# A change to a kernel

A Trainium2 kernel in Tile for eight cores. Each change is traced through the code before it is run; then its result is given, and at the end why.

## The reference

~~~python
import jax, jax.numpy as jnp
from jax import lax
import numpy as np
D_MODEL = 1024
BATCH = 1
SEQ = 2048
DEPTH = 1
POOL_WINDOWS = (2, 4, 8, 16)
POOL_GROUPS = len(POOL_WINDOWS)
POOL_GROUP_DIM = D_MODEL // 8
POOL_WIDTH = POOL_GROUPS * POOL_GROUP_DIM
HGRN_HEAD_DIM = 128
HGRN_HEADS = D_MODEL // HGRN_HEAD_DIM
HGRN_WIDTH = HGRN_HEADS * HGRN_HEAD_DIM
CHUNK = 64
NORM_EPS = 1e-6
IN_SIZES = (POOL_WIDTH, POOL_WIDTH, HGRN_WIDTH, HGRN_WIDTH, HGRN_WIDTH, HGRN_WIDTH, D_MODEL, D_MODEL)
IN_WIDTH = sum(IN_SIZES)
kernel_name = "hybrid_pool_hgrn2_gated_block"
def rms_norm(x, g):
    xf = x.astype(jnp.float32)
    y = xf * lax.rsqrt(jnp.mean(xf * xf, axis=-1, keepdims=True) + NORM_EPS)
    return (y * g.astype(jnp.float32)).astype(x.dtype)
def multiscale_pool(u):
    b, s, _ = u.shape
    uf = u.astype(jnp.float32)
    csum = lax.cumsum(uf, axis=1)
    pos = jnp.arange(s, dtype=jnp.float32) + 1.0
    outs = []
    for gi, w in enumerate(POOL_WINDOWS):
        sl = slice(gi * POOL_GROUP_DIM, (gi + 1) * POOL_GROUP_DIM)
        cg = csum[:, :, sl]
        prev = jnp.pad(cg, ((0, 0), (w, 0), (0, 0)))[:, :s]
        count = jnp.minimum(pos, float(w))[None, :, None]
        outs.append((cg - prev) / count - uf[:, :, sl])
    return jnp.stack(outs, axis=2)
def _hgrn2_chunk_step(state, inp):
    q, k, v, logf = inp
    cum = jnp.cumsum(logf, axis=2)
    o_inter = jnp.einsum('bhtk,bhkv->bhtv', q * jnp.exp(cum), state)
    c = q.shape[2]
    causal = jnp.tril(jnp.ones((c, c), dtype=bool))[:, :, None]
    diff = cum[:, :, :, None, :] - cum[:, :, None, :, :]
    decay = jnp.where(causal, jnp.exp(jnp.minimum(diff, 0.0)), 0.0)
    scores = jnp.sum(q[:, :, :, None, :] * k[:, :, None, :, :] * decay, axis=-1)
    o = o_inter + jnp.einsum('bhts,bhsv->bhtv', scores, v)
    last = cum[:, :, -1:, :]
    new_state = (jnp.exp(last[:, :, 0, :])[..., None] * state
                 + jnp.einsum('bhsk,bhsv->bhkv', k * jnp.exp(last - cum), v))
    return new_state, o
def hgrn2(q, k, v, logf):
    b, s, h, dk = q.shape
    n = s // CHUNK
    def to_chunks(t):
        return t.reshape(b, n, CHUNK, h, t.shape[-1]).transpose(1, 0, 3, 2, 4)
    state0 = jnp.zeros((b, h, dk, v.shape[-1]), jnp.float32)
    _, o = lax.scan(_hgrn2_chunk_step, state0,
                    (to_chunks(q), to_chunks(k), to_chunks(v), to_chunks(logf)))
    return o.transpose(1, 0, 3, 2, 4).reshape(b, s, h, v.shape[-1])
def setup_float32(seed: int = 0) -> dict:
    key = jax.random.key(0)
    ks = jax.random.split(key, 16)
    L, D = DEPTH, D_MODEL
    nrm = jax.random.normal
    return {
        "x": nrm(ks[0], (BATCH, SEQ, D), jnp.float32),
        "c": nrm(ks[1], (BATCH, D), jnp.float32),
        "w_ada": nrm(ks[2], (L, D, 3 * D), jnp.float32) * (0.5 * D ** -0.5),
        "b_ada": nrm(ks[3], (L, 3 * D), jnp.float32) * 0.02,
        "g_pre": 1.0 + 0.02 * nrm(ks[4], (L, D), jnp.float32),
        "g_post": 1.0 + 0.02 * nrm(ks[5], (L, D), jnp.float32),
        "w_in": nrm(ks[6], (L, D, IN_WIDTH), jnp.float32) * D ** -0.5,
        "pool_w": nrm(ks[7], (L, POOL_GROUPS, POOL_GROUP_DIM, POOL_GROUP_DIM), jnp.float32) * POOL_GROUP_DIM ** -0.5,
        "pool_scale": 1.0 + 0.02 * nrm(ks[8], (L, POOL_WIDTH), jnp.float32),
        "lb_logits": nrm(ks[9], (L, HGRN_WIDTH), jnp.float32),
        "hgrn_norm_g": 1.0 + 0.02 * nrm(ks[10], (L, HGRN_HEAD_DIM), jnp.float32),
        "w_pool_o": nrm(ks[11], (L, POOL_WIDTH, D), jnp.float32) * POOL_WIDTH ** -0.5,
        "w_hgrn_o": nrm(ks[12], (L, HGRN_WIDTH, D), jnp.float32) * HGRN_WIDTH ** -0.5,
        "w_out": nrm(ks[13], (L, D, D), jnp.float32) * D ** -0.5,
    }
def reference_float32(x, c, w_ada, b_ada, g_pre, g_post, w_in, pool_w, pool_scale, lb_logits,
              hgrn_norm_g, w_pool_o, w_hgrn_o, w_out):
    b, s, d = x.shape
    p = jax.nn.softmax(lb_logits.astype(jnp.float32), axis=0)
    lower_bounds = jnp.cumsum(p, axis=0) - p[0:1]
    split_idx = np.cumsum(IN_SIZES)[:-1].tolist()
    c_act = jax.nn.silu(c)
    for l in range(DEPTH):
        ada = c_act @ w_ada[l] + b_ada[l]
        shift, scale, gate = jnp.split(ada[:, None, :], 3, axis=-1)
        h = rms_norm(x, g_pre[l]) * (1.0 + scale) + shift
        (pv, pg, hq, hf, hi, hg, mg_pool, mg_hgrn) = jnp.split(h @ w_in[l], split_idx, axis=-1)
        pooled = multiscale_pool(pv)
        pooled = jnp.einsum('bsgc,gcd->bsgd', pooled, pool_w[l].astype(jnp.float32))
        pooled = pooled.reshape(b, s, POOL_WIDTH) * pool_scale[l]
        branch_a = (pooled.astype(x.dtype) * jax.nn.silu(pg)) @ w_pool_o[l]
        shp = (b, s, HGRN_HEADS, HGRN_HEAD_DIM)
        lb = jnp.clip(lower_bounds[l], 0.0, 1.0).reshape(HGRN_HEADS, HGRN_HEAD_DIM)
        zf = hf.astype(jnp.float32).reshape(shp)
        f = lb + (1.0 - lb) * jax.nn.sigmoid(zf)
        logf = jnp.log(jnp.maximum(f, 1e-30))
        k = 1.0 - f
        q = jax.nn.silu(hq.astype(jnp.float32)).reshape(shp)
        v = hi.astype(jnp.float32).reshape(shp)
        o = hgrn2(q, k, v, logf)
        o = rms_norm(o, hgrn_norm_g[l]).astype(x.dtype).reshape(b, s, HGRN_WIDTH)
        branch_b = (o * jax.nn.silu(hg)) @ w_hgrn_o[l]
        merged = jax.nn.sigmoid(mg_pool) * branch_a + jax.nn.sigmoid(mg_hgrn) * branch_b
        y = merged @ w_out[l]
        x = x + gate * rms_norm(y, g_post[l])
    return x
_drawn_inputs = setup_float32
def setup_float32(seed=0):
    import zlib
    import numpy as np
    out = dict(_drawn_inputs(seed))
    spreads = {}
    factors = {'g_pre': 6.838, 'g_post': 22.411, 'pool_scale': 26.62, 'hgrn_norm_g': 64.0}
    for name, (base, spread) in spreads.items():
        noise = np.random.default_rng([zlib.crc32(name.encode()), seed]).standard_normal(out[name].shape)
        drawn = base * np.exp(spread * noise) if base else spread * noise
        out[name] = __import__('jax').numpy.asarray(drawn.astype(out[name].dtype))
    for name, factor in factors.items():
        out[name] = (out[name] * factor).astype(out[name].dtype)
    return out
def setup_inputs():
    return {k: jnp.asarray(v).astype(jnp.bfloat16) for k, v in setup_float32(0).items()}
def reference(**inputs):
    out = reference_float32(**{k: v.astype(jnp.float32) for k, v in inputs.items()})
    return jax.tree.map(lambda v: v.astype(jnp.bfloat16), out)
~~~

## The kernel

This version passes the check below. Parts that the changes do not touch are left out, as marked.

~~~python
import ml_dtypes
import numpy as np
import concourse.bass as bass
from concourse import mybir
from concourse.libnrt import PhysicalAddress, get_dma_mask_from_physical, logical_to_physical_core_id
BF = mybir.dt.bfloat16
F32 = mybir.dt.float32
U8 = mybir.dt.uint8
ACT = mybir.ActivationFunctionType
OP = mybir.AluOpType
NCORE = 8
D = 1024
KT = 8
P = 128
HALF = 1024
HALO = 16
EPS = 1e-6
WINDOWS = (2, 4, 8, 16)
MASKED = (1, 2, 4, 8)
def input_shard_spec():
    m = ("core_a", "core_b", "hbm")
    return {"w_ada": (None, m, None), "c": (None, m)}
def _level_masks():
    out = np.zeros((P, len(MASKED), 8, 64), np.uint8)
    s = np.arange(P)[:, None]
    r = np.arange(64)[None, :]
    for i, b in enumerate(MASKED):
        t = (r // b) * 2 * b + b + r % b
        m = (s // (2 * b) == t // (2 * b)) & (s % (2 * b) < b)
        out[:, i, :, :] = m[:, None, :]
    return out.reshape(P, -1)
def _same_token(m, dtype):
    i = np.arange(P)
    return (i[:, None] % m == i[None, :] % m).astype(dtype)
def _core_table():
    tab = np.zeros((NCORE, 4 * HALO + 2), np.float32)
    for r in range(NCORE):
        pos = r * P + np.arange(HALO) + 1.0
        for g, w in enumerate(WINDOWS):
            tab[r, g * HALO : (g + 1) * HALO] = 1.0 / np.minimum(pos, w)
        tab[r, 64] = 0.0 if r == 0 else 1.0
        tab[r, 65] = 1.0
    return tab
def kernel(tc, ins, outs):
    nc = tc.nc
    V, S, G, T = nc.vector, nc.scalar, nc.gpsimd, nc.tensor
# ... lines 47 to 54 left out
    with contextlib.ExitStack() as es:
        cst = es.enter_context(tc.sbuf_pool(name="cst", bufs=1))
        wp = es.enter_context(tc.sbuf_pool(name="wp", bufs=1))
        hp = es.enter_context(tc.sbuf_pool(name="hp", bufs=1))
        wk = es.enter_context(tc.sbuf_pool(name="wk", bufs=2))
# ... lines 60 to 62 left out
        po = es.enter_context(tc.psum_pool(name="po", bufs=1))
        hand = {mybir.EngineType.PE, mybir.EngineType.SP, mybir.EngineType.Activation}
        start = contextlib.ExitStack()
        start.enter_context(tc.manual_schedule(engines=hand | {mybir.EngineType.Pool, mybir.EngineType.DVE}))
        x = ins["x"]
        w_in = ins["w_in"]
        xo = cst.tile([P, 2, D], BF, name="xo")
        xh = cst.tile([2 * HALO, D], BF, name="xh")
        crow = cst.tile([1, P], BF, name="crow")
        rows = cst.tile([48, P], BF, name="rows")
        ident = cst.tile([P, P], BF, name="ident")
        masks = cst.tile([P, 4, 512], U8, name="masks")
        tab = cst.tile([P, 66], F32, name="tab")
        mhalf = cst.tile([P, 8], F32, name="mhalf")
        epsb = cst.tile([P, 1], F32, name="epsb")
        pair = cst.tile([P, P], BF, name="pair")
        quad = cst.tile([P, P], F32, name="quad")
        gp4 = cst.tile([P, 256], BF, name="gp4")
        gp2 = cst.tile([P, 512], BF, name="gp2")
        wada = wp.tile([P, 3 * D], BF, name="wada", tag="w8", bufs=6)
        wh = wp.tile([P, KT, 4, P], BF, name="wh")
        wmg = [wp.tile([P, KT, 512], BF, name=f"wmg{i}", tag="w8", bufs=6) for i in range(4)]
        wpv = wp.tile([P, KT, 512], BF, name="wpv", tag="w8", bufs=6)
        wpg = wp.tile([P, KT, 512], BF, name="wpg", tag="w8", bufs=6)
        poolw = wp.tile([P, 4, P], BF, name="poolw")
        wpo = wp.tile([P, 4, D], BF, name="wpo", tag="w8", bufs=6)
        hall = [hp.tile([P, NCORE, KT, P], BF, name=f"hall{h}", tag="h16", bufs=2) for h in range(2)]
        dma = nc.sync.dma_start
        gdma = nc.gpsimd.dma_start
        def after(inst, on):
            tc.add_manual_dep(
                inst.ins,
                on.ins.name,
                mybir.DependencyInfo(mybir.DependencyClass.Sync, mybir.DependencyReason.DATA),
                reason="load order",
            )
            return inst
        def wcols(lo, n):
            return w_in[0, :, lo : lo + n].rearrange("(k p) n -> p k n", p=P)
        def load_wh(j, lo=0, hi=KT):
            src = w_in[0, lo * P : hi * P, bass.ds(pid * P + 1024 * (j + 1), P)]
            return dma(out=wh[:, lo:hi, j, :], in_=src.rearrange("(k p) n -> p k n", p=P))
        nc.scalar.dma_start(out=ident[:], in_=ident_d[:, :])
        dma(out=crow[:], in_=ins["c"][:, :])
        for i in range(2):
            dma(out=wada[:, i * D : (i + 1) * D], in_=ins["w_ada"][0, :, i * D : (i + 1) * D])
        dma(out=xo[:, 0, :], in_=x[0, bass.ds(pid * P, P), :])
        dma(out=xo[:, 1, :], in_=x[0, bass.ds(pid * P + HALF, P), :])
        dma(out=xh[0:HALO, :], in_=x[0, bass.ds((pid * P + 2 * HALF - HALO) % (2 * HALF), HALO), :])
        dma(out=xh[HALO:, :], in_=x[0, bass.ds(pid * P + HALF - HALO, HALO), :])
        load_wh(1, 0, 4)
        G.memset(mhalf[:], -0.5)
# ... lines 115 to 118 left out
        gdma(out=rows[20:21, :], in_=ins["hgrn_norm_g"][:, :])
        gdma(out=rows[21:45, :], in_=ins["b_ada"].rearrange("a (k p) -> (a k) p", p=P))
        ada_own = [cst.tile([P, n], F32, name=f"ada_own{n}") for n in (16, 8)]
        adac = [cst.tile([P, NCORE, n], F32, name=f"adac{n}") for n in (16, 8)]
        hts2 = hp.tile([P, 2, KT, P], BF, name="hts2")
        hts = [hts2[:, h] for h in range(2)]
        hpl = hp.tile([P, KT, 2 * P + 2 * HALO], BF, name="hpl")
        hth = hpl[:, :, 2 * P :]
        og = [hp.tile([P, NCORE, P], BF, name=f"og{h}") for h in range(2)]
        ogr = [hp.tile([P, NCORE, P], BF, name=f"ogr{h}") for h in range(2)]
        ces = contextlib.ExitStack()
        coll = ces.enter_context(
            tc.collective(
                replica_groups=[list(range(NCORE))],
                shared_outs=[adac[0][:], adac[1][:], hall[0][:], hall[1][:], ogr[0][:], ogr[1][:]],
                sems=8,
            )
        )
        sem = coll.sems
        srcs = [xo[:, 0, :], xo[:, 1, :], xh[:]]
        ss = cst.tile([P, 4], F32, name="ss")
        rs = cst.tile([P, 3], F32, name="rs")
        xp = {}
        def square(i):
            n = P if i < 2 else 2 * HALO
            sq = wk.tile([P, D], BF, name="sq", tag="tmp", bufs=4)
            if i == 0:
                S.activation(sq[:, 0:512], srcs[0][:, 0:512], ACT.Square, scale=1.0 / 32, accum_out=ss[:, 0:1])
                V.tensor_tensor_reduce(
                    sq[:, 512:], srcs[0][:, 512:], srcs[0][:, 512:], 1.0 / D, 0.0, OP.mult, OP.add, accum_out=ss[:, 3:4]
                )
                return
            S.activation(sq[0:n, :], srcs[i], ACT.Square, scale=1.0 / 32, accum_out=ss[0:n, i : i + 1])
        def rstd(i):
            if i == 0:
                V.scalar_tensor_tensor(rs[:, 0:1], ss[:, 0:1], EPS, ss[:, 3:4], OP.add, OP.add)
            else:
                V.tensor_scalar_add(rs[:, i : i + 1], ss[:, i : i + 1], EPS)
            G.tensor_tensor(rs[:, i : i + 1], rs[:, i : i + 1], mhalf[:, 0:1], OP.pow)
        dg = {}
        def diag(i):
            n = P if i < 2 else 2 * HALO
            dg[i] = cst.tile([P, 2, n], BF, name=f"dg{i}")
            V.tensor_scalar(dg[i][0:n, 0, :], ident[0:n, 0:n], rs[0:n, i : i + 1], None, OP.mult)
            V.scalar_tensor_tensor(dg[i][0:n, 1, :], ident[0:n, 0:n], rs[0:n, i : i + 1], dg[i][0:n, 0, :], OP.mult, OP.subtract)
        def normed(i):
            n = P if i < 2 else 2 * HALO
            groups = ((0, 1), (2, 3), (4, 6), (5, 7)) if i == 0 else ((0, 1, 4, 6), (2, 3, 5, 7))
            pools = (ptr, ptr, pmm, pmm) if i == 0 else (psc, psc) if i == 1 else (ptr, ptr)
            tags = {id(ptr): "tr", id(pmm): "mm", id(psc): "sc"}
            for p0 in range(0, len(groups), 2):
                ts = [pools[p0 + q].tile([P, 4, n], F32, name="xp", tag=tags[id(pools[p0 + q])]) for q in range(2)]
                for q in range(2):
                    for m, k in enumerate(groups[p0 + q]):
                        xp[i, k] = ts[q][:, m, :]
                        for e in range(2):
                            T.matmul(xp[i, k], srcs[i][0:n, k * P : (k + 1) * P], dg[i][0:n, e, :], start=e == 0, stop=e == 1)
        def modulate(i, ks):
            dst = hts[i] if i < 2 else hth
            for k in ks:
                src = xp[i, k]
                if k in (2, 3, 5, 7):
                    S.activation(dst[:, k, :], src, ACT.Identity, bias=sh[:, k : k + 1], scale=am[:, k : k + 1])
                else:
                    V.tensor_scalar(dst[:, k, :], src, am[:, k : k + 1], sh[:, k : k + 1], OP.mult, OP.add)
        def spread(h, part, sg_):
            inc = coll.remote_dma_broadcast_einops(hall[h][:, :, part, :], hts[h][:, part, :], remote_sem=sg_, repeat="R p k f -> S p R k f")
            coll.wait_inc(sg_, inc, acquire=[hall[h][:, :, part, :]])
        wz = gp2
        V.memset(wz[:], 0.0)
        wt = po.tile([P, 512], F32, name="wt", tag="o")
        def spin(n, m=512):
            for _ in range(n):
                T.matmul(wt[:, 0:m], wz[:, 0:P], wz[:, 0:m], start=True, stop=True)
        V.memset(ss[:], 1.0)
        spin(5)
        ccp = ptr.tile([P, 2], BF, name="ccp", tag="tr")
        T.transpose(ccp[:, 0:1], crow[:], ident[0:1, 0:1])
        spin(3)
        spin(1, P)
        ccol = cst.tile([P, 1], F32, name="ccol")
        V.tensor_copy(ccol[:], ccp[:, 0:1])
        csig = cst.tile([P, 1], F32, name="csig")
        S.activation(csig[:], ccol[:], ACT.Sigmoid)
        cact = cst.tile([P, 1], BF, name="cact")
        V.tensor_mul(cact[:], ccol[:], csig[:])
        adap = psc.tile([P, 24], F32, name="adap", tag="sc")
        def ada_part(i, adap):
            lo, n = ((0, 16), (16, 8))[i]
            for j in range(lo, lo + n):
                T.matmul(adap[:, j : j + 1], wada[:, j * P : (j + 1) * P], cact[:], start=True, stop=True)
            return V.tensor_copy(ada_own[i][:], adap[:, lo : lo + n])
        def ada_share(i):
            inc = coll.remote_dma_broadcast_einops(adac[i][:], ada_own[i][:], remote_sem=sem[(0, 7)[i]], repeat="R p j -> S p R j")
            coll.wait_inc(sem[(0, 7)[i]], inc, acquire=[adac[i][:]])
        ada_done = ada_part(0, adap)
        ada_share(0)
        square(0)
        square(1)
        for i in range(2):
            after(dma(out=wmg[0][:, :, i * 256 : (i + 1) * 256], in_=wcols(5120 + 256 * i, 256)), ada_done)
        load_wh(1, 4, 8)
        colp = pmm.tile([P, 48], BF, name="colp", tag="mm")
        T.transpose(colp[:, 0:45], rows[0:45, :], ident[0:45, 0:45])
        cols = cst.tile([P, 48], F32, name="cols")
        gb1 = cst.tile([P, 8], F32, name="gb1")
        rstd(0)
        V.tensor_copy(cols[:, 0:45], colp[:, 0:45])
        V.scalar_tensor_tensor(gb1[:], cols[:, 29:37], 1.0, cols[:, 0:8], OP.add, OP.mult)
        spin(4)
        diag(0)
        normed(0)
        adaf = cst.tile([P, 24], F32, name="adaf")
        V.tensor_reduce(adaf[:, 0:16], adac[0][:].rearrange("p r j -> p j r"), op=OP.add, axis=mybir.AxisListType.X)
        am = cst.tile([P, 8], F32, name="am")
        sh = cst.tile([P, 8], F32, name="sh")
        V.tensor_mul(am[:], adaf[:, 8:16], cols[:, 0:8])
        V.tensor_add(am[:], am[:], gb1[:])
        V.tensor_add(sh[:], adaf[:, 0:8], cols[:, 21:29])
        rstd(1)
        modulate(0, range(0, 4))
        spread(0, slice(0, 4), sem[1])
        modulate(0, range(4, 6))
        spread(0, slice(4, 6), sem[5])
        modulate(0, range(6, 8))
        spread(0, slice(6, 8), sem[6])
        mark = cst.tile([P, 1], BF, name="mark")
        begun = V.tensor_copy(mark[:], hts[0][:, 7, 0:1])
        after(load_wh(0), begun)
        load_wh(2)
        load_wh(3)
        dma(out=wada[:, 2 * D :], in_=ins["w_ada"][0, :, 2 * D :])
        diag(1)
        gates = hp.tile([P, 16, 2, P], BF, name="gates")
        halves = {}
        def gate_half(h, ms):
            if ms[0] == 0:
                halves[h] = pmm.tile([P, 4, P], F32, name="mg", tag="mm")
            for i in ms:
                for k in range(KT):
                    T.matmul(halves[h][:, i, :], wmg[0][:, k, i * P : (i + 1) * P], hts[h][:, k, :], start=k == 0, stop=k == KT - 1)
            if ms[-1] == 3:
                S.activation(gates[:, 0:4, h, :], halves[h][:], ACT.Sigmoid)
        def gate_group(i, j):
            mg = pmm.tile([P, 2, 2, P], F32, name="mg", tag="mm")
            for m in range(2):
                for k in range(KT):
                    T.matmul(mg[:, m], wmg[i][:, k, (2 * j + m) * P : (2 * j + m + 1) * P], hts2[:, :, k, :], start=k == 0, stop=k == KT - 1)
            lo = 4 * i + 2 * j
            S.activation(gates[:, lo : lo + 2], mg[:], ACT.Sigmoid)
# ... lines 269 to 272 left out
        gate_half(0, range(2, 4))
        gate_half(1, range(4))
        rstd(2)
        diag(2)
        normed(2)
        modulate(2, range(8))
        dma(out=masks[:], in_=mask_d[:, :].rearrange("p (l n) -> p l n", l=4))
        dma(out=tab[:], in_=tab_d[bass.ds(pid, 1), :].partition_broadcast(P))
        hold = cst.tile([P, 1], BF, name="hold")
        for h in range(2):
            V.tensor_copy(hpl[:, :, h * P : (h + 1) * P], hts[h])
        held = G.tensor_copy(hold[:], hth[:, 0, 0:1])
        spread(1, slice(0, KT), sem[2])
        after(dma(out=wpv[:], in_=wcols(0, 512)), held)
        dma(out=wmg[1][:], in_=wcols(5632, 512))
# ... lines 288 to 295 left out
        gpb = cst.tile([P, D], BF, name="gpb")
        def gate_vector(gpr):
            for n in range(2):
                gpp = pmm.tile([P, 512], F32, name="gpp", tag="mm")
                for k in range(4):
                    T.matmul(gpp[:, k * P : (k + 1) * P], gpr[:, 4 * n + k, :], ident[:], start=True, stop=True)
                S.copy(gpb[:, n * 512 : (n + 1) * 512], gpp[:])
                S.copy(gp2[64 * n : 64 * n + 64, :], gpp[64 * n : 64 * n + 64, :])
        class Head:
            pass
        CL = 2
        def chunks(tl, n):
            return tl[:, n * 512 : (n + 1) * 512].rearrange("p (g t c) -> p g c t", t=P, c=CL)
        def by_group(ps):
            return ps[:].rearrange("p (g c) t -> p g c t", c=CL)
        def chunk(tl, cc):
            return tl[:].rearrange("p (g t c) -> p g t c", t=P, c=CL)[:, cc // CL, :, cc % CL]
        def head_tiles(h):
            s = Head()
            s.h = h
            s.zf = {}
            s.q0 = wk.tile([P, HALF], BF, name="q0")
            s.qs = wk.tile([P, HALF], BF, name="qs")
            s.ks = wk.tile([P, HALF], BF, name="ks")
            s.ff = wk.tile([P, HALF], F32, name="ff")
            s.fb = wk.tile([P, HALF], BF, name="fb")
            s.vt = wk.tile([P, 8, P], BF, name="vt")
            s.sg = wk.tile([P, 8, P], BF, name="sg")
            return s
        def zf_part(s, n, ks):
            if ks[0] == 0:
                s.zf[n] = pmm.tile([P, 4, P], F32, name="zf", tag="mm")
            for k in ks:
                T.matmul(s.zf[n][:], wh[:, k, 1, :], hall[s.h][:, 4 * n : 4 * n + 4, k, :], start=k == 0, stop=k == KT - 1)
        def zf_group(s, n, ks=range(KT)):
            zf_part(s, n, ks)
# ... lines 332 to 337 left out
            if n == 1:
# ... lines 339 to 341 left out
                while b <= P:
                    tv = s.tf[-1][:].rearrange("p (n two c) -> p n two c", two=2, c=CL)
                    tn = wk.tile([P, HALF // b], F32, name=f"t{b}", bufs=1)
                    G.tensor_tensor(tn[:].rearrange("p (n c) -> p n c", c=CL), tv[:, :, 0, :], tv[:, :, 1, :], OP.mult)
                    s.tf.append(tn)
                    b *= 2
        def zq_group(s, n):
            zq = pmm.tile([P, 4, P], F32, name="zq", tag="mm")
            for k in range(KT):
                T.matmul(zq[:], wh[:, k, 0, :], hall[s.h][:, 4 * n : 4 * n + 4, k, :], start=k == 0, stop=k == KT - 1)
            sgq = wk.tile([P, 4, P], F32, name="sgq", tag="tmp", bufs=4)
            S.activation(sgq[:], zq[:], ACT.Sigmoid)
            V.tensor_mul(chunks(s.q0, n), by_group(zq), by_group(sgq))
            if n == 1:
                V.tensor_mul(s.qs[:], s.q0[:], s.fb[:])
        def zv_group(s, c2):
            zv = pmm.tile([P, 2, 256], F32, name="zv", tag="mm")
            for j in range(2):
                for k in range(KT):
                    T.matmul(zv[:, j, :], hall[s.h][:, 2 * c2 + j, k, :], wh[:, k, 2:4, :], start=k == 0, stop=k == KT - 1)
            S.copy(s.vt[:, 2 * c2 : 2 * c2 + 2, :], zv[:, :, 0:P])
            sgg = wk.tile([P, 2, P], F32, name="sgg")
            S.activation(sgg[:], zv[:, :, P:], ACT.Sigmoid)
            zg = wk.tile([P, 2, P], F32, name="zg")
            S.copy(zg[:], zv[:, :, P:])
            G.tensor_mul(s.sg[:, 2 * c2 : 2 * c2 + 2, :], zg[:], sgg[:])
        carry = [None]
        def attention(s):
            h = s.h
            sc = wk.tile([P, 8, P], BF, name="sc")
            scf = sc[:].rearrange("p c t -> p (c t)")
            for n in range(2):
                p0 = psc.tile([P, 4, P], F32, name="p0", tag="sc")
                for c in range(4):
                    T.matmul(p0[:, c, :], chunk(s.ks, 4 * n + c), chunk(s.q0, 4 * n + c), start=True, stop=True)
                V.tensor_mul(sc[:, 4 * n : 4 * n + 4, :], p0[:], ident[:].unsqueeze(1).to_broadcast([P, 4, P]))
            yield
            b = 1
            li = 0
            while b <= 64:
                m = P // (2 * b)
                mm = m * 8 // CL
                pl = psc.tile([P, 8, 64], F32, name="pl", tag="sc")
                for c in range(8):
                    qv = chunk(s.qs, c).rearrange("p (n two b) -> p n two b", two=2, b=b)[:, :, 1, :]
                    T.matmul(pl[:, c, :], chunk(s.ks, c), qv, start=True, stop=True)
                if b < 64:
                    tb = wk.tile([P, HALF // (2 * b)], BF, name=f"tb{2 * b}", bufs=1)
# ... lines 390 to 396 left out
                if b <= 8:
                    dst = scf.rearrange("p (n two b) -> p n two b", two=2, b=b)[:, :, 1, :]
                    plv = pl[:].rearrange("p c (n b) -> p (c n) b", b=b)
                    V.copy_predicated(dst, masks[:, li, :].rearrange("p (n b) -> p n b", b=b), plv)
                else:
                    for i in range(m):
                        lo = 2 * b * i
                        S.copy(sc[lo : lo + b, :, lo + b : lo + 2 * b], pl[lo : lo + b, :, b * i : b * i + b])
                b *= 2
                li += 1
                yield
            kp = ptr.tile([P, 8, P], BF, name="kp", tag="tr")
            for c in range(8):
                T.transpose(kp[:, c, :], chunk(s.ks, c), ident[:])
            kt = wk.tile([P, 8, P], BF, name="kt", bufs=1)
            S.copy(kt[:], kp[:])
            yield
            sb = wk.tile([P, 8, P], BF, name="sb", bufs=1)
            last = s.tf[-1]
            for n in range(2):
                ds = ptr.tile([P, 4, P], F32, name="ds", tag="tr")
                for c in range(4):
                    T.matmul(ds[:, c, :], kt[:, 4 * n + c, :], s.vt[:, 4 * n + c, :], start=True, stop=True)
                for c in range(4):
# ... lines 421 to 423 left out
                    sf = wk.tile([P, P], F32, name="sf", bufs=4)
# ... lines 425 to 430 left out
            so = cst.tile([P, 8], F32, name=f"so{h}")
            yield
            for n in range(2):
                op = (po if n == 0 else ptr).tile([P, 4, P], F32, name="op", tag="o" if n == 0 else "tr")
# ... lines 435 to 440 left out
                osq = wk.tile([P, 4, P], BF, name="osq", tag="tmp", bufs=4)
# ... lines 442 to 445 left out
                G.tensor_scalar_add(so[:, sn], so[:, sn], EPS)
                G.tensor_tensor(so[:, sn], so[:, sn], mhalf[:, 0:4], OP.pow)
                yield
                yield
                on = wk.tile([P, 4, P], F32, name="on", tag="tmp", bufs=4)
# ... lines 451 to 453 left out
            if h == 0:
                ada_share(1)
            inc = coll.remote_dma_broadcast_einops(ogr[h][:], og[h][:], remote_sem=sem[3 + h], rearrange="R p S v -> S p R v")
            coll.wait_inc(sem[3 + h], inc, acquire=[ogr[h][:]])
        pa = hp.tile([P, 4, 2 * P], BF, name="pa")
        seg = HALO + P
        pst = {}
        def pool_v(g):
            w = WINDOWS[g]
            pv = pmm.tile([P, 512], F32, name="pv", tag="mm")
            gs = slice(g * P, (g + 1) * P)
            for k in range(KT):
                T.matmul(pv[:, 0 : 2 * P + 2 * HALO], wpv[:, k, gs], hpl[:, k, :], start=k == 0, stop=k == KT - 1)
            u = wk.tile([P, 2, seg], F32, name="u")
            V.tensor_copy(u[:, :, HALO:], pv[:, 0:256].rearrange("p (h t) -> p h t", h=2))
            V.tensor_mul(
                u[:, :, 0:HALO],
                pv[:, 256 : 256 + 2 * HALO].rearrange("p (h t) -> p h t", h=2),
                tab[:, 64:66].unsqueeze(2).to_broadcast([P, 2, HALO]),
            )
            cur = u
            st = 1
            while st < w:
                nx = wk.tile([P, 2, seg], F32, name=f"ws{st}", tag="ws")
                lo = 2 * st - 1
                V.tensor_tensor(nx[:, :, lo:], cur[:, :, lo:], cur[:, :, lo - st : seg - st], OP.add)
                cur = nx
                st *= 2
            pl_ = wk.tile([P, 1, HALO], F32, name="pl_")
            V.tensor_tensor(pl_[:, 0, 0:HALO], cur[:, 0, HALO : 2 * HALO], tab[:, g * HALO : (g + 1) * HALO], OP.mult)
            pb = wk.tile([P, 2, P], BF, name="pb")
            V.scalar_tensor_tensor(pb[:], cur[:, :, HALO:], 1.0 / w, u[:, :, HALO:], OP.mult, OP.subtract)
            V.tensor_sub(pb[:, 0, 0:HALO], pl_[:, 0, 0:HALO], u[:, 0, HALO : 2 * HALO])
            pst[g] = pb
        def pool_g(g):
            gs = slice(g * P, (g + 1) * P)
            pg = pmm.tile([P, 2, P], F32, name="pg", tag="mm")
            for k in range(KT):
                T.matmul(pg[:], wpg[:, k, gs], hts2[:, :, k, :], start=k == 0, stop=k == KT - 1)
            sp = wk.tile([P, 2, P], F32, name="sp")
            S.activation(sp[:], pg[:], ACT.Sigmoid)
            V.tensor_mul(sp[:], sp[:], pg[:])
            pst[g] = (pst[g], sp)
        def pool_p(g):
            pb, sp = pst[g]
            pp = ptr.tile([P, 2, P], F32, name="pp", tag="tr")
            T.matmul(pp[:], poolw[:, g, :], pb[:], start=True, stop=True)
            V.scalar_tensor_tensor(pa[:, g, :], pp[:].rearrange("p h t -> p (h t)"), cols[:, 16 + g : 17 + g], sp[:].rearrange("p h t -> p (h t)"), OP.mult, OP.mult)
        ma = hp.tile([P, 8, 2, P], BF, name="ma")
        def branch_a(j):
            ba = pmm.tile([P, 4, P], F32, name="ba", tag="mm")
            for m in range(4):
                for g in range(4):
                    T.matmul(ba[:, m, :], wpo[:, g, (4 * j + m) * P : (4 * j + m + 1) * P], pa[:, g, 0:P], start=g == 0, stop=g == 3)
            V.tensor_mul(ma[:, 4 * j : 4 * j + 4, 0, :], ba[:], gates[:, 4 * j : 4 * j + 4, 0, :])
        bas = {}
        def branch_a2(i):
            for n in range(2):
                bas[i, n] = (pmm if i else ptr).tile([P, 4, 64], F32, name="ba2", tag="mm" if i else "tr")
                for m in range(4):
                    for g in range(4):
                        T.matmul(
                            bas[i, n][:, m, :],
                            wpo[:, g, (4 * n + m) * P : (4 * n + m + 1) * P],
                            pa[:, g, P + 64 * i : P + 64 * i + 64],
                            start=g == 0,
                            stop=g == 3,
                        )
        def gated(i, n):
            ts = slice(64 * i, 64 * i + 64)
            cs = slice(4 * n, 4 * n + 4)
            V.tensor_mul(ma[:, cs, 1, ts], bas[i, n][:], gates[:, cs, 1, ts])
        mbs, ots, yps = {}, {}, {}
        def o_in(h):
            gp_ = ptr.tile([P, 8, P], BF, name="gp_", tag="tr")
            for k in range(KT):
                T.transpose(gp_[:, k, :], ogr[h][:, k, :], ident[:])
            ots[h] = wk.tile([P, 8, P], BF, name="ot", tag="omt", bufs=2)
            S.activation(ots[h][:], gp_[:], ACT.Copy, scale=cols[:, 20:21])
            mbs[h] = wk.tile([P, 8, P], BF, name="mb", tag="q0")
        gens = []
        def tick():
            for g in list(reversed(gens)):
                try:
                    next(g)
                except StopIteration:
                    gens.remove(g)
# ... lines 541 to 566 left out
        ada_part(1, psc.tile([P, 24], F32, name="adap", tag="sc"))
        who = hp.tile([P, KT, D], BF, name="who", tag="h16", bufs=2)
        wout = hp.tile([P, KT, D], BF, name="wout", tag="h16", bufs=2)
        dma(out=who[:], in_=ins["w_hgrn_o"][0].rearrange("(k p) n -> p k n", p=P))
        dma(out=wout[:], in_=ins["w_out"][0].rearrange("(k p) n -> p k n", p=P))
        dma(out=pair[:], in_=pair_d[:, :])
        dma(out=quad[:], in_=quad_d[:, :])
        def gate_project():
            gp = cst.tile([P, 8], BF, name="gp")
            V.tensor_reduce(adaf[:, 16:24], adac[1][:].rearrange("p r j -> p j r"), op=OP.add, axis=mybir.AxisListType.X)
            V.tensor_add(adaf[:, 16:24], adaf[:, 16:24], cols[:, 37:45])
            V.tensor_mul(gp[:], adaf[:, 16:24], cols[:, 8:16])
            gpr = wk.tile([P, 8, P], BF, name="gpr", tag="tmp", bufs=4)
            V.tensor_copy(gpr[:], gp[:].unsqueeze(2).to_broadcast([P, 8, P]))
            gate_vector(gpr)
        for step in "V0 m10 G0 V1 m11 P0 G1 V2 m20 P1 G2 V3 m21 P2 G3 m30 O0 P3 m31".split():
            a = int(step[1])
            if step == "m30":
                gate_project()
            if step[0] == "V":
                pool_v(a)
            elif step[0] == "G":
                pool_g(a)
            elif step[0] == "P":
                pool_p(a)
                continue
            elif step[0] == "O":
                o_in(a)
                continue
            else:
                gate_group(a, int(step[2]))
            tick()
        while gens:
            tick()
        late.close()
        es.enter_context(tc.manual_schedule(engines=hand | {mybir.EngineType.DVE}))
        colq = [512 * (e % 2) + 256 * (e // 2) for e in range(4)]
        S.activation(hold[:], gates[:, 15, 1, 0:1], ACT.Sqrt)
# ... lines 605 to 609 left out
        outb = [
            wk.tile([P, D], BF, name="outb0", tag="qs"),
            wk.tile([P, 512], BF, name="outb1", tag="ks"),
            wk.tile([P, 256], BF, name="outb2", tag="fb"),
            wk.tile([P, 256], BF, name="outb3", tag="vt"),
        ]
        recv = [[wp.tile([P, 4, D], BF, name=f"recv{h}{j}", tag="w8", bufs=6) for j in range(2)] for h in range(2)]
        x2 = wk.tile([P, 512], BF, name="x2", tag="sg")
        x4 = wk.tile([P, 2, 256], BF, name="x4", tag="kt", bufs=1)
# ... lines 619 to 626 left out
        recvq = wp.tile([P, 2, 4, 512], BF, name="recvq", tag="w8", bufs=6)
# ... lines 628 to 631 left out
        for j in range(2):
            dma(out=recvq[:, j], in_=x[0, 0:512, 0:512].rearrange("(r p) d -> p r d", p=P))
        gat = es.enter_context(tc.collective(replica_groups=[list(range(NCORE))], shared_outs=landings, sems=12))
        def landing(g, j):
            if g < 2:
                return recv[g][j][0 : (P, 64)[g]]
            return recvq[64 * (g - 2) : 64 * (g - 1), j]
        def source(g, n):
            return outb[0][:, pieces[0][n]] if g == 0 else outb[g][64 * n : 64 * n + 64, :]
        def sem_of(g, n, j):
            return gat.sems[4 * g + 2 * n + j if g < 2 else 4 + 2 * g + j]
        expect = {}
        pieces = [(slice(0, 512), slice(512, 1024))] * 2 + [(slice(0, 256), slice(256, 512))] * 2
        def send(*groups):
            for arm in tc.SwitchCoreId([mybir.EngineType.Pool], n=128):
                rank = arm.logical % NCORE
                base = arm.logical - rank
                phys = [logical_to_physical_core_id(base + r, arm.node_id_4) for r in range(NCORE)]
                dst = PhysicalAddress.from_phys(phys[0], node_id=arm.node_id_4)
                incs = [bin(get_dma_mask_from_physical(p, phys[0])).count("1") for p in phys]
                j = rank // 4
                for g in groups:
                    if rank > 0 or g > 1:
                        for n, sl in enumerate(pieces[g]):
                            gat.remote_dma(
                                landing(g, j)[:, rank % 4, sl],
                                source(g, n),
                                remote_sem=sem_of(g, n, j),
                                pid=dst.pnc,
                                routing_id=dst.rid,
                                dma_engine_mask=get_dma_mask_from_physical(phys[rank], phys[0]),
                            )
                    if rank == 0:
                        if g == 0:
                            gat.wait_entry_barrier(synchronizes=landings)
                        if g < 2:
                            expect[g] = (sum(incs[1:4]), sum(incs[4:8]))
                        else:
                            expect[g] = (2 * sum(incs[0:4]), 2 * sum(incs[4:8]))
        def collect(g):
            whole = [slice(0, 512)]
            for n, sl in enumerate(pieces[g] if g < 2 else whole):
                for j in range(2):
                    for arm in tc.SwitchCoreId([mybir.EngineType.Pool], n=128):
                        if arm.logical % NCORE == 0:
                            gat.wait_inc(sem_of(g, n, j), expect[g][j], acquire=[landing(g, j)[:, :, sl]])
            rows_ = out[0, HALF * (g > 0) : HALF * (g > 0) + HALF, :].rearrange("(r p) d -> p r d", p=P)
            if g < 2:
                rows_ = rows_[0 : (P, 64)[g]]
                with tc.If(pid == 0):
                    for n, sl in enumerate(pieces[g]):
                        if g == 0 or n == 0:
                            for i in range(n, n + 1 + g):
                                dma(out=rows_[:, 0, pieces[g][i]], in_=source(g, i))
                        for j in range(2):
                            lo = 1 - j
                            dma(out=rows_[:, 4 * j + lo : 4 * j + 4, sl], in_=landing(g, j)[:, lo:, sl])
                return
        def store4():
            rows_ = out[0, HALF:, :].rearrange("(r p) d -> p r d", p=P)
            with tc.If(pid == 0):
                for g in (2, 3):
                    for j in range(2):
                        for e in range(2):
                            dma(
                                out=rows_[32 * g : 32 * g + 32, 4 * j : 4 * j + 4, 512 * e : 512 * e + 512],
                                in_=landing(g, j)[32 * e : 32 * e + 32],
                            )
        def branch_b(h, n):
            bb = pmm.tile([P, 4, P], F32, name="bb", tag="mm")
            for i in range(4):
                for k in range(KT):
                    T.matmul(bb[:, i, :], who[:, k, (4 * n + i) * P : (4 * n + i + 1) * P], ots[h][:, k, :], start=k == 0, stop=k == KT - 1)
            tm = wk.tile([P, 4, P], BF, name="tm", tag="tmp", bufs=4)
            V.tensor_mul(tm[:], bb[:], gates[:, 8 + 4 * n : 12 + 4 * n, h, :])
            V.tensor_add(mbs[h][:, 4 * n : 4 * n + 4, :], tm[:], ma[:, 4 * n : 4 * n + 4, h, :])
        banks = ((0, 512), (512, 256), (768, 256))
        def project(h, n, ks):
            lo, w = banks[n]
            if ks[0] == 0:
                yps[h, n] = (psc if n < 2 else pmm).tile([P, w], F32, name="yp", tag="sc" if n < 2 else "mm")
            for k in ks:
                T.matmul(yps[h, n][:], mbs[h][:, k, :], wout[:, k, lo : lo + w], start=k == 0, stop=k == KT - 1)
        subs = ((0, 320), (320, 192))
        def project2(n, ks):
            lo, w = subs[n]
            first = (1, n) not in yps
            if first:
                yps[1, n] = psc.tile([P, w], F32, name="yq", tag="sc")
# ... lines 721 to 729 left out
        def project4(g, ks):
            first = g not in yps
            if first:
                yps[g] = pmm.tile([P, 256], F32, name="yf", tag="mm")
# ... lines 734 to 743 left out
        def merge(g, ms):
            bbs[g, ms[0]] = pmm.tile([P, 4, 64], F32, name="bh", tag="mm")
            for m in ms:
                for k in range(KT):
                    T.matmul(
                        bbs[g, ms[0]][:, m - ms[0], :],
                        who[:, k, m * P : m * P + P],
                        ots[1][:, k, 64 * g : 64 * g + 64],
                        start=k == 0,
                        stop=k == KT - 1,
                    )
        def join(g, ms):
            lo, n = ms[0], len(ms)
            ts = slice(64 * g, 64 * g + 64)
            tm = wk.tile([P, 4, 64], BF, name="tm", tag="tmp", bufs=4)
            V.tensor_mul(tm[:, 0:n], bbs[g, lo][:, 0:n], gates[:, 8 + lo : 8 + lo + n, 1, ts])
            V.tensor_add(mbs[1][:, lo : lo + n, ts], tm[:, 0:n], ma[:, lo : lo + n, 1, ts])
        def inverse(ysum):
            yr = wk.tile([P, 1], F32, name="yri", bufs=4)
            S.activation(yr[:], ysum[:], ACT.Sqrt, bias=epsb[:])
            V.reciprocal(yr[:], yr[:])
            return yr
        def square2(yss, yt, n):
            lo, w = subs[n]
            ysq = wk.tile([P, 512], BF, name="ysq", tag="tmp", bufs=4)
            S.activation(ysq[:, 0:w], yps[1, n][:], ACT.Square, scale=1.0 / 32, accum_out=yss[:, n : n + 1])
            V.tensor_mul(yt[:, lo : lo + w], yps[1, n][:], gp2[:, lo : lo + w])
        yss4, yts4 = {}, {}
        def square4(g):
            yss4[g] = wk.tile([P, 1], F32, name="yss4")
            yts4[g] = wk.tile([P, 256], F32, name="yt4", tag="ff")
            ysq = wk.tile([P, 512], BF, name="ysq", tag="tmp", bufs=4)
            S.activation(ysq[:, 0:256], yps[g][:], ACT.Square, scale=1.0 / 32, accum_out=yss4[g][:])
            V.tensor_mul(yts4[g][:], yps[g][:], gp4[:])
        lo4, hi4 = range(0, 4), range(4, 8)
        def finish():
            ys = wk.tile([P, 3], F32, name="ys")
            yr = wk.tile([P, 1], F32, name="yr")
            yt = wk.tile([P, D], F32, name="yt", tag="ff")
            for n, (lo, w) in enumerate(banks):
                yp = yps[0, n]
                ysq = wk.tile([P, 512], BF, name="ysq", tag="tmp", bufs=4)
# ... lines 786 to 813 left out
        yss2 = wk.tile([P, 2], F32, name="yss2")
        yhl = wk.tile([P, 4], BF, name="yhl")
        yt2 = wk.tile([P, 512], F32, name="yt2", tag="ff")
# ... lines 817 to 823 left out
        ysum = ptr.tile([P, 1], F32, name="ysum", tag="tr")
# ... lines 825 to 836 left out
        def total4(g):
            sums[g] = ptr.tile([P, 1], F32, name="ysum", tag="tr")
            T.matmul(sums[g][:], quad[:], yss4[g][:], start=True, stop=True)
        def out4(g):
            yr4 = inverse(sums[g])
            V.scalar_tensor_tensor(outb[g][:], yts4[g][:], yr4[:], x4[:, g - 2, :], OP.mult, OP.add)
# ... lines 843 to 855 left out
~~~

## The check

Each version is built for the chip and then run in the instruction-level simulator with its race detector on. The run must end, and the outputs must be finite and agree with the reference within bounds. A version can fail by a data race, a semaphore race, a deadlock, NaN or inf, wrong values, a read of memory that it has not written, or a refusal by the build. The simulator fills memory that was never written with NaN and refuses most reads of bytes that still belong to an earlier tile. Tile gives a tile its slot at its first write; tiles of one tag take their slots in the order in which the code first writes them, while other ready work may be reordered; a deadlock over slots is found when the kernel is built. The race detector takes semaphore waits and drains, with what follows from them, as order. Queue order serves between TensorE's matmuls and transposes, except in the row-tile case below; on another engine it does not order a compute instruction's write after an earlier compute instruction's read, whatever the distance. It also counts as data races, when nothing orders them, two engines on one PSUM bank and 32-partition quadrant, reads included; two matmuls from different row tiles of one tiling mode into one bank and quadrant; and two Pool instructions in which different Q7 cores both read or both write the same 16 partitions, the cores being counted from each operand's start partition. A wait on an engine's compute instruction covers its earlier compute instructions. Most reads of SBUF or PSUM bytes last written under another tensor's name are refused, padding included.

## Change 1, to the kernel above

~~~diff
--- before.py
+++ after.py
@@ -119,7 +119,8 @@
         gdma(out=rows[20:21, :], in_=ins["hgrn_norm_g"][:, :])
         gdma(out=rows[21:45, :], in_=ins["b_ada"].rearrange("a (k p) -> (a k) p", p=P))
         ada_own = [cst.tile([P, n], F32, name=f"ada_own{n}") for n in (16, 8)]
-        adac = [cst.tile([P, NCORE, n], F32, name=f"adac{n}") for n in (16, 8)]
+        adab = cst.tile([P, NCORE + 1, 16], F32, name="adab")
+        adac = [adab[:, 0:NCORE, :], cst.tile([P, NCORE, 8], F32, name="adac8")[:]]
         hts2 = hp.tile([P, 2, KT, P], BF, name="hts2")
         hts = [hts2[:, h] for h in range(2)]
         hpl = hp.tile([P, KT, 2 * P + 2 * HALO], BF, name="hpl")
@@ -130,7 +131,7 @@
         coll = ces.enter_context(
             tc.collective(
                 replica_groups=[list(range(NCORE))],
-                shared_outs=[adac[0][:], adac[1][:], hall[0][:], hall[1][:], ogr[0][:], ogr[1][:]],
+                shared_outs=[adac[0], adac[1], hall[0][:], hall[1][:], ogr[0][:], ogr[1][:]],
                 sems=8,
             )
         )
@@ -139,6 +140,7 @@
         ss = cst.tile([P, 4], F32, name="ss")
         rs = cst.tile([P, 3], F32, name="rs")
         xp = {}
+        ON_ACT = (2, 3, 5, 7)
         def square(i):
             n = P if i < 2 else 2 * HALO
             sq = wk.tile([P, D], BF, name="sq", tag="tmp", bufs=4)
@@ -155,29 +157,23 @@
             else:
                 V.tensor_scalar_add(rs[:, i : i + 1], ss[:, i : i + 1], EPS)
             G.tensor_tensor(rs[:, i : i + 1], rs[:, i : i + 1], mhalf[:, 0:1], OP.pow)
-        dg = {}
-        def diag(i):
-            n = P if i < 2 else 2 * HALO
-            dg[i] = cst.tile([P, 2, n], BF, name=f"dg{i}")
-            V.tensor_scalar(dg[i][0:n, 0, :], ident[0:n, 0:n], rs[0:n, i : i + 1], None, OP.mult)
-            V.scalar_tensor_tensor(dg[i][0:n, 1, :], ident[0:n, 0:n], rs[0:n, i : i + 1], dg[i][0:n, 0, :], OP.mult, OP.subtract)
         def normed(i):
             n = P if i < 2 else 2 * HALO
-            groups = ((0, 1), (2, 3), (4, 6), (5, 7)) if i == 0 else ((0, 1, 4, 6), (2, 3, 5, 7))
+            xn = wk.tile([P, D], BF, name="xn", tag="tmp", bufs=4)
             pools = (ptr, ptr, pmm, pmm) if i == 0 else (psc, psc) if i == 1 else (ptr, ptr)
             tags = {id(ptr): "tr", id(pmm): "mm", id(psc): "sc"}
-            for p0 in range(0, len(groups), 2):
-                ts = [pools[p0 + q].tile([P, 4, n], F32, name="xp", tag=tags[id(pools[p0 + q])]) for q in range(2)]
-                for q in range(2):
-                    for m, k in enumerate(groups[p0 + q]):
-                        xp[i, k] = ts[q][:, m, :]
-                        for e in range(2):
-                            T.matmul(xp[i, k], srcs[i][0:n, k * P : (k + 1) * P], dg[i][0:n, e, :], start=e == 0, stop=e == 1)
+            ts = [pl.tile([P, 4, n], BF, name="xp", tag=tags[id(pl)]) for pl in pools]
+            for a in range(2):
+                V.tensor_scalar(xn[0:n, a * 512 : a * 512 + 512], srcs[i][0:n, a * 512 : a * 512 + 512], rs[0:n, i : i + 1], None, OP.mult)
+                for k in ((0, 1, 2, 3), (4, 6, 5, 7))[a]:
+                    on_act = k in ON_ACT
+                    xp[i, k] = ts[on_act + (2 * a if i == 0 else 0)][:, k // 2, :]
+                    T.transpose(xp[i, k], xn[0:n, k * P : (k + 1) * P], ident[0:n, 0:n])
         def modulate(i, ks):
             dst = hts[i] if i < 2 else hth
             for k in ks:
                 src = xp[i, k]
-                if k in (2, 3, 5, 7):
+                if k in ON_ACT:
                     S.activation(dst[:, k, :], src, ACT.Identity, bias=sh[:, k : k + 1], scale=am[:, k : k + 1])
                 else:
                     V.tensor_scalar(dst[:, k, :], src, am[:, k : k + 1], sh[:, k : k + 1], OP.mult, OP.add)
@@ -185,17 +181,14 @@
             inc = coll.remote_dma_broadcast_einops(hall[h][:, :, part, :], hts[h][:, part, :], remote_sem=sg_, repeat="R p k f -> S p R k f")
             coll.wait_inc(sg_, inc, acquire=[hall[h][:, :, part, :]])
         wz = gp2
-        V.memset(wz[:], 0.0)
+        G.memset(wz[:], 0.0)
         wt = po.tile([P, 512], F32, name="wt", tag="o")
         def spin(n, m=512):
             for _ in range(n):
                 T.matmul(wt[:, 0:m], wz[:, 0:P], wz[:, 0:m], start=True, stop=True)
         V.memset(ss[:], 1.0)
-        spin(5)
         ccp = ptr.tile([P, 2], BF, name="ccp", tag="tr")
         T.transpose(ccp[:, 0:1], crow[:], ident[0:1, 0:1])
-        spin(3)
-        spin(1, P)
         ccol = cst.tile([P, 1], F32, name="ccol")
         V.tensor_copy(ccol[:], ccp[:, 0:1])
         csig = cst.tile([P, 1], F32, name="csig")
@@ -209,9 +202,10 @@
                 T.matmul(adap[:, j : j + 1], wada[:, j * P : (j + 1) * P], cact[:], start=True, stop=True)
             return V.tensor_copy(ada_own[i][:], adap[:, lo : lo + n])
         def ada_share(i):
-            inc = coll.remote_dma_broadcast_einops(adac[i][:], ada_own[i][:], remote_sem=sem[(0, 7)[i]], repeat="R p j -> S p R j")
-            coll.wait_inc(sem[(0, 7)[i]], inc, acquire=[adac[i][:]])
+            inc = coll.remote_dma_broadcast_einops(adac[i], ada_own[i][:], remote_sem=sem[(0, 7)[i]], repeat="R p j -> S p R j")
+            coll.wait_inc(sem[(0, 7)[i]], inc, acquire=[adac[i]])
         ada_done = ada_part(0, adap)
+        spin(2)
         ada_share(0)
         square(0)
         square(1)
@@ -221,20 +215,17 @@
         colp = pmm.tile([P, 48], BF, name="colp", tag="mm")
         T.transpose(colp[:, 0:45], rows[0:45, :], ident[0:45, 0:45])
         cols = cst.tile([P, 48], F32, name="cols")
-        gb1 = cst.tile([P, 8], F32, name="gb1")
         rstd(0)
         V.tensor_copy(cols[:, 0:45], colp[:, 0:45])
-        V.scalar_tensor_tensor(gb1[:], cols[:, 29:37], 1.0, cols[:, 0:8], OP.add, OP.mult)
+        V.tensor_copy(adab[:, 8, 0:8], colp[:, 21:29])
+        V.tensor_scalar_add(adab[:, 8, 8:16], colp[:, 29:37], 1.0)
         spin(4)
-        diag(0)
         normed(0)
         adaf = cst.tile([P, 24], F32, name="adaf")
-        V.tensor_reduce(adaf[:, 0:16], adac[0][:].rearrange("p r j -> p j r"), op=OP.add, axis=mybir.AxisListType.X)
+        V.tensor_reduce(adaf[:, 0:16], adab[:].rearrange("p r j -> p j r"), op=OP.add, axis=mybir.AxisListType.X)
+        sh = adaf
         am = cst.tile([P, 8], F32, name="am")
-        sh = cst.tile([P, 8], F32, name="sh")
         V.tensor_mul(am[:], adaf[:, 8:16], cols[:, 0:8])
-        V.tensor_add(am[:], am[:], gb1[:])
-        V.tensor_add(sh[:], adaf[:, 0:8], cols[:, 21:29])
         rstd(1)
         modulate(0, range(0, 4))
         spread(0, slice(0, 4), sem[1])
@@ -248,7 +239,6 @@
         load_wh(2)
         load_wh(3)
         dma(out=wada[:, 2 * D :], in_=ins["w_ada"][0, :, 2 * D :])
-        diag(1)
         gates = hp.tile([P, 16, 2, P], BF, name="gates")
         halves = {}
         def gate_half(h, ms):
@@ -273,7 +263,6 @@
         gate_half(0, range(2, 4))
         gate_half(1, range(4))
         rstd(2)
-        diag(2)
         normed(2)
         modulate(2, range(8))
         dma(out=masks[:], in_=mask_d[:, :].rearrange("p (l n) -> p l n", l=4))
@@ -571,18 +560,20 @@
         dma(out=wout[:], in_=ins["w_out"][0].rearrange("(k p) n -> p k n", p=P))
         dma(out=pair[:], in_=pair_d[:, :])
         dma(out=quad[:], in_=quad_d[:, :])
-        def gate_project():
+        def gate_rows():
             gp = cst.tile([P, 8], BF, name="gp")
-            V.tensor_reduce(adaf[:, 16:24], adac[1][:].rearrange("p r j -> p j r"), op=OP.add, axis=mybir.AxisListType.X)
+            V.tensor_reduce(adaf[:, 16:24], adac[1].rearrange("p r j -> p j r"), op=OP.add, axis=mybir.AxisListType.X)
             V.tensor_add(adaf[:, 16:24], adaf[:, 16:24], cols[:, 37:45])
             V.tensor_mul(gp[:], adaf[:, 16:24], cols[:, 8:16])
             gpr = wk.tile([P, 8, P], BF, name="gpr", tag="tmp", bufs=4)
             V.tensor_copy(gpr[:], gp[:].unsqueeze(2).to_broadcast([P, 8, P]))
-            gate_vector(gpr)
+            return gpr
         for step in "V0 m10 G0 V1 m11 P0 G1 V2 m20 P1 G2 V3 m21 P2 G3 m30 O0 P3 m31".split():
             a = int(step[1])
-            if step == "m30":
-                gate_project()
+            if step == "G3":
+                gpr = gate_rows()
+            if step == "P3":
+                gate_vector(gpr)
             if step[0] == "V":
                 pool_v(a)
             elif step[0] == "G":
~~~

### Trace

1. Hunks in order.
   - `adab` [P,9,16] F32 replaces `adac16`. `adac[0]` becomes rows 0..7 of it, and `adac[1]` is now an AP.
   - `shared_outs` drops `[:]` on the first two entries.
   - `ON_ACT = (2, 3, 5, 7)` is named.
   - `diag` goes. `normed` scales rows into `xn` (wk tag "tmp") and transposes them into BF PSUM tiles (tags "tr", "mm", "sc"); the indexing of `xp` is new.
   - `wz` is cleared by Pool, and `spin` calls are moved or removed.
   - `ada_share` uses the APs directly.
   - `gb1` goes. `adab[:, 8, :]` receives the bias and the bias plus one, the reduce takes nine rows, and `sh = adaf`.
   - `diag(1)` and `diag(2)` go.
   - `gate_project` is split: `gate_rows` before G3, `gate_vector` before P3.

2. Does `adab` mix local and remote bytes wrongly? The remote broadcast lands in rows 0..7, bytes 0..511 of each partition. `V.tensor_copy(adab[:, 8, 0:8], colp[:, 21:29])` and `V.tensor_scalar_add(adab[:, 8, 8:16], colp[:, 29:37], 1.0)` fill bytes 512..575. The ranges are disjoint and under one tensor name. The reduce over r = 0..8 reads both; `coll.wait_inc(..., acquire=[adac[i]])` covers the remote part, and Tile tracks the two V writes. All 16 columns of row 8 are written, so no unwritten word is read.

3. Is the arithmetic the same after `gb1` goes? Formerly am = scale·g + (b+1)·g. Now `adaf[:, 8:16]` = scale + b + 1, multiplied by `cols[:, 0:8]`, which is equal. `sh` was `adaf[:, 0:8]` + `cols[:, 21:29]`; row 8 supplies the same columns, and `sh[:, k : k + 1]` with k below 8 stays in 0..7 of `adaf`. The values agree.

4. Is the Pool memset of `wz` legal and ordered? `gp2` is in SBUF, where Pool may write. Its readers are the `spin` matmuls, behind Tile's dependency. The later `S.copy(gp2[...])` comes after those reads in code. `wt` now gets its first write at `spin(2)`, still the first "o" tile among the printed lines. The transpose of `crow` depends on `ident` and `crow` only, so the removed spins take no needed wait away.

5. Are the new transposes legal? The output is BF, the input `xn` is BF and the identity is BF, which fits the rule that a transpose writes its input dtype. The Trainium skill states that 2-byte transposes write pairs as aligned words. Here the runs are 128 or 32 elements at starts of 256m or 64m bytes, so every pair is aligned. A tile [P,4,128] BF takes 1024 bytes, inside one bank. VectorE and ScalarE may read BF from PSUM. For i=2, `xn[0:32, ...]` with `ident[0:32, 0:32]` gives [128,32], and only the written partitions are read.

6. Slots of "tmp": `xn` is 1024·2 = 2048 bytes, the same as `sq`, so the tag does not grow. `sq` 0, `sq` 1 and `xn` 0 occupy three of four slots, and `xn` is released by its transposes. The PSUM tile counts are two "tr" and two "mm" for i=0, two "sc" for i=1 and two "tr" for i=2, as before the change.

7. Where does each `xp[i, k]` land? The line is `xp[i, k] = ts[on_act + (2 * a if i == 0 else 0)][:, k // 2, :]`. By hand for i=0, a=0:
   - k=0: not in `ON_ACT`, `ts[0][:, 0]`.
   - k=1: not in `ON_ACT`, `ts[0][:, 0]`.
   - k=2: in `ON_ACT`, `ts[1][:, 1]`.
   - k=3: in `ON_ACT`, `ts[1][:, 1]`.

   For a=1:
   - k=4: `ts[2][:, 2]`.
   - k=6: `ts[2][:, 3]`.
   - k=5: `ts[3][:, 2]`.
   - k=7: `ts[3][:, 3]`.

   So k=0 and k=1 name the same 256 bytes, and so do k=2 and k=3. The index `k // 2` separates only sets with one member per pair (0,1), (2,3) and so on, which {0,1,4,6} and {2,3,5,7} are not.

8. Could the reads of k=0 come before the write of k=1? `normed(0)` emits all eight transposes before `modulate(0, range(0, 4))` is emitted, and Tile's dependency keeps the read of k=0 behind the write of k=1. The transpose for k=1 overwrites k=0's block: the Trainium skill says a 2-byte transpose never accumulates and always overwrites. `modulate` for k=0 therefore scales columns 128..255 of x with `am[:, 0]` and `sh[:, 0]`, and k=2 receives block 3's data.

9. Do other trips escape? For i=1 and i=2 the off set goes to `ts[0]` at 0, 0, 2, 3 and the on set to `ts[1]` at 1, 1, 2, 3: the same two collisions. Thus h loses blocks 0 and 2 in both halves and the halo. Two of eight contraction blocks carry the wrong features into `zf`, `zq`, `zv`, pools and gates.

10. Would the checker stop earlier on this? Both writes are TensorE from the same row tile, so queue order serves. V reads `ts[0]` and S reads `ts[1]`, separate tiles and hence separate banks. The untouched blocks `ts[0][:, 1]` and `ts[1][:, 0]` are never read, so no NaN enters. The inputs stay finite normalised values.

11. `gate_rows` at G3 reads `adac[1]` earlier than at m30. Its writer is `ada_share(1)` at the end of head 0's `attention`. The generators are started in left-out lines, so whether that end is traced before G3 cannot be counted here. `gpr` holds one of four "tmp" slots from G3 to P3, across the ticks of G3 and m30; `osq` and `on` have three others. No failure follows from printed lines. The gate product itself is unchanged.

12. Weighing: the collision in step 7 is certain on every schedule and gives finite wrong features in a quarter of the contraction. The read at G3 is only possible and rests on unseen lines. No printed line points to a build refusal or a race. The forecast is a run that ends with finite outputs far from the reference.

Verdict before the run: it gives wrong values (chance of passing: 3 in 100).

### Result

The version gave wrong values.

~~~text
AssertionError: relative error 9.910409e-01 > 2e-2
assert 0.9910409121694435 < 0.02
~~~

## Trying a fix

Step 7 found it: the relative error of 0.991 against the limit 2e-2 comes from `k // 2`, which gives k=0 and 1, and k=2 and 3, one block each. A repair needs one member of each pair in `ON_ACT`; this mends all three `normed` calls and keeps `modulate` agreeing.

~~~diff
--- before.py
+++ after.py
@@ -141,5 +141,5 @@
         rs = cst.tile([P, 3], F32, name="rs")
         xp = {}
-        ON_ACT = (2, 3, 5, 7)
+        ON_ACT = (1, 3, 5, 7)
         def square(i):
             n = P if i < 2 else 2 * HALO
~~~

Even k take blocks 0 to 3 of the VectorE tiles and odd k blocks 0 to 3 of the ScalarE tiles, so no two transposes share a block, and each engine still reads banks of its own. Tile counts stay the same. A remaining risk is the extra BF rounding of `xn` against 2e-2. The finite result speaks against an unwritten `adac[1]` at G3. Chance of passing: 87 in 100.

The patched version passed the check.

The pass confirms that the collision was the fault; the patched version was not run on a chip. The patch cures it: each block has its own address. It swaps two blocks between engines, k=1 to ScalarE and k=2 to VectorE. "A repair needs one member of each pair in `ON_ACT`" is too strong: the position in the `xp[i, k]` line could be taken from the order within each set, with `ON_ACT` left alone.

## Why change 1 failed

The deciding rule comes from the code: two blocks that live together in one tile need two positions. Before the change, `for m, k in enumerate(groups[p0 + q])` counted the position within each group, so it was distinct whatever the grouping. `k // 2` is distinct only where each set holds one of every pair. A chip would compute the same wrong values (not run there).

The trace in hindsight. The forecast was right, by the true cause. Steps 7 and 9 decided it, by working out the index for all eight k and for all three trips. Recounted, they hold: two blocks of eight are lost. Step 11 rested on left-out lines: where `attention` ends relative to G3. The patched version differs from the failing one only in the `ON_ACT` line, so it keeps the early `gate_rows`, the shared `adab`, the Pool memset and the moved and removed spins; its pass shows that together they do not fail the check.

To carry over. When a change regroups blocks inside shared tiles and computes the position by a formula, evaluate tile and position for every index, and check that no two blocks live together have both the same tile and the same position.
